# Two-layer transformer trunk with differential and latent attention and adaptive norms

A Trainium2 kernel in Tile, and a series of changes to it. Each change is traced through the code, then its result is given.

The kernel runs 1024 tokens of width 1024 through two attention layers of eight heads each, splitting the fp32 operands of its large products into high and low F32R parts so that TensorE forms products as sums of partial products. Each head is processed as eight tiles of 128 rows: scores go to PSUM, V takes the row maximum, S applies `Exp`, the probabilities are transposed into `pt` tiles, and `pv` accumulates them against the values. Work for later tiles is queued by tile number in `prep`, `post` and `due`, while streams of projection matmuls fill the gaps on PE. In the last head of a layer, `Pre.step` already starts the output projection of the first two token tiles in the two `acc` banks, which `out_proj` then completes. Tile supplies semaphores and slots; `behind`, `in_turn`, `pin` and `pin_last` add ordering between instructions of one engine.

## The inputs

The reference program's inputs, by name, type and shape:

~~~text
x: float32 [1, 1024, 1024]
c: float32 [1, 1024]
positions: int32 [1, 1024]
ada_w0: float32 [1024, 3072]
ada_b0: float32 [3072]
norm_g0: float32 [1024]
w_in0: float32 [1024, 4096]
lam_q1: float32 [64]
lam_k1: float32 [64]
lam_q2: float32 [64]
lam_k2: float32 [64]
subln_g: float32 [128]
w_out0: float32 [1024, 1024]
ada_w1: float32 [1024, 3072]
ada_b1: float32 [3072]
norm_g1: float32 [1024]
w_in1: float32 [1024, 1728]
q_a_norm_g: float32 [384]
w_q_b: float32 [384, 1536]
kv_a_norm_g: float32 [256]
w_kv_b: float32 [256, 2048]
w_out1: float32 [1024, 1024]
final_norm_g: float32 [1024]
~~~

## The kernel

This version passes the check below. Parts that the changes do not touch are left out, as marked.

~~~python
import math
from contextlib import ExitStack, nullcontext
import numpy as np
import concourse.bass as bass
import concourse.tile as tile
from concourse import mybir
from concourse._compat import with_exitstack
from concourse.masks import make_identity
F32 = mybir.dt.float32
F32R = mybir.dt.float32r
I32 = mybir.dt.int32
BF16 = mybir.dt.bfloat16
AF = mybir.ActivationFunctionType
ALU = mybir.AluOpType
AX = mybir.AxisListType
PSUM = bass.MemoryType.PSUM
DRAM = bass.MemoryType.DRAM
P = 128
D = 1024
T = 1024
NT = T // P
KT = D // P
HF = 512
NH = 8
QL = 384
KVL = 256
EPS = 1e-6
_W = [("norm_g0", KT), ("ada_bsh0", KT), ("ada_bsc0", KT), ("norm_g1", KT), ("ada_bsh1", KT),
      ("ada_bsc1", KT), ("subln_g", 1), ("q_a_norm_g", 3), ("kv_a_norm_g", 2), ("inv", 1), ("ada_bg0", KT), ("ada_bg1", KT)]
VEC, NVEC = {}, 0
# ... lines 31 to 33 left out
DEF = 7
ROT = 3
# ... lines 36 to 39 left out
V1_BUF = (0, 1, 0, 1, 0, 1, 1, 1)
SPL1 = 2
Z_PRE = 16
V_LATE = 6
MODS = (2, 2, 2, 2, 3, 2, 0, 0)
QA_V = 16
V_IN = 4
V1_AT = ((2, 4), (3, 4), (0, 6), (0, 6))
OT1_AT = 5
NORM_AT = 4
PRE0 = (0, 0, 0, 0, 0, 0, 1, 1, 1, 2, 1)
PRE1 = (0,0,0,0,0,0,1,1,1,1,1)
OW0 = (3, 4)
OP0 = (6, 4)
OW1 = (2, 4)
OP1 = (12, 4)
LAST = [(((0, 1, 2, 3), 0, HF),), (((0, 1), 0, HF), ((2,), 0, HF), ((3,), 0, 256), ((3,), 256, HF))]
Z_LAST = 4
FILL7 = ((0, 1, 1, 1, 1, 0),) * 4
G_WAIT = 3
G_LATE = 3
G1_AT = 7
VB = (2, 5)
WV1 = 6
ADA_B = 6
WARM_X = (4, 6, 6, 10)
WARM_H = 12
WARM_C = 32
X1_AT = 6
HL_V = (0, 1)
SPLIT_AT = 4
PV_AT = 6
FACTOR_AT = (1, 3, 3)
Q_CHUNK = 6
HOLD = 5
SIN_AT = 1
SKEW1 = 3
X_ACT0 = (0, 2)
X_CUT = 256
FIN_LAG = 1
SKEW = 1
GUARD = 2.0 ** 40
FMAX = 3.4028e38
# ... lines 83 to 85 left out
def f32v(ap):
    return ap.bitcast(F32)
@with_exitstack
def trunk(ctx: ExitStack, tc: tile.TileContext, A, out):
    nc = tc.nc
    SP, PE, V, S, G = nc.sync, nc.tensor, nc.vector, nc.scalar, nc.gpsimd
    def pool(stack, name, bufs=1, side="left", space=None):
        kw = dict(name=name, bufs=bufs, reuse_waits="tile")
        if space is not None:
            kw["space"] = space
            if space == DRAM:
                kw.pop("reuse_waits")
        else:
            kw["side"] = side
        return stack.enter_context(tc.tile_pool(**kw))
# ... lines 101 to 104 left out
    NB = {}
# ... lines 106 to 114 left out
    def bank(tag, name, shape=None):
        nonlocal turn
        if tag == "acc":
            turn += 1
            if (turn - 1) % (2 + NB.get("accx", 0)) < 2:
                return psa.tile([P, HF], F32, name=name, tag="acc", bufs=2)
            tag = "accx"
        return ps.tile(shape or [P, HF], F32, name=name, tag=tag, bufs=NB[tag])
    dr = pool(ctx, "dr", bufs=1, space=DRAM)
    wst = pool(ctx, "wst", side="right")
    vS = [[dr.tile([4, 2, P, 2, 4, P], F32, name=f"vS{l}_{f}") for f in range(2)] for l in range(2)]
    oS = [dr.tile([NH, 2, 2, P, HF], F32, name=f"oS{l}") for l in range(2)]
    x1S = dr.tile([NT, P, D], F32, name="x1S")
    zS = dr.tile([NH, 2, P, HF], F32, name="zS")
    gateS = [dr.tile([D], F32, name=f"gateS{l}") for l in range(2)]
    ident = const.tile([P, P], F32, name="ident")
    make_identity(nc, ident)
    ones = const.tile([P, P], F32, name="ones")
    V.memset(ones, 1.0)
    cosT = const.tile([P, T], F32, name="cosT")
    sinT = const.tile([P, T], F32, name="sinT")
    vec = const.tile([P, NVEC], F32, name="vec")
    SP.dma_start(vec, A["vec"])
    def part(name):
        lo, n = VEC[name]
        return vec[:, lo : lo + n]
    mods = []
    for l in range(2):
        a_ = const.tile([P, KT], F32, name=f"moda{l}")
        b_ = const.tile([P, KT], F32, name=f"modb{l}")
        mods.append((part(f"norm_g{l}"), part(f"ada_bsh{l}"), part(f"ada_bsc{l}"), a_, b_))
    g8 = const.tile([P, 1], F32, name="g8")
    V.tensor_scalar(g8, part("subln_g"), 0.5 * (1.0 - LAM0) * math.sqrt(P) / GUARD, None, op0=ALU.mult)
    qag, kvg, inv = part("q_a_norm_g"), part("kv_a_norm_g"), part("inv")
    neglam = const.tile([P, 1], F32, name="neglam")
    mhalf = const.tile([P, 4], F32, name="mhalf")
    V.memset(mhalf, -0.5)
    def rsqrt(w, n):
        y = sm.tile([P, n], F32, name="rq_y")
        G.tensor_tensor(out=y, in0=w, in1=mhalf[:, :n], op=ALU.pow)
        return y
    def rsqrt8k(w):
        y, u = sm.tile([P, 1], F32, name="rq_y"), sm.tile([P, 1], F32, name="rq_t")
# ... lines 158 to 164 left out
    def pin_last(ins):
        return tc.keep_in_program_order(ins) if closing[0] else ins
    def pin(ins):
        return tc.keep_in_program_order(ins) if pinned[0] else ins
# ... lines 169 to 174 left out
    mk = {}
    def behind(eng):
        return tc.issue_after(mk[eng]) if eng in mk else nullcontext()
    def in_turn(ins):
        return tc.keep_in_program_order(ins) if mk else ins
    def load_strip(srcs, nks, wp=None, pair_of=None):
        return split_strip(fetch_strip(srcs, nks), wp, pair_of)
    def fetch_strip(srcs, nks, held=None):
        raws = []
        for src, nk in zip(srcs, nks):
            raw = wst.tile([P, HF], F32, name="wraw", tag="wraw", bufs=2)
# ... lines 186 to 198 left out
    def split_raw(raw, nk, wp=None, pair_of=None, lo_on=None):
# ... lines 200 to 203 left out
        else:
            h_ = (wp or wst).tile([P, HF], F32R, name="wh", tag="whl", bufs=4 if wp else 6)
            l_ = (wp or wst).tile([P, HF], F32R, name="wl", tag="whl", bufs=4 if wp else 6)
# ... lines 207 to 252 left out
        def __init__(self):
            self.q = []
        def add(self, *entries):
            self.q += entries
# ... lines 257 to 261 left out
        def flush(self):
            while self.q:
                self.tick()
    side = Side()
    class Stream:
        def __init__(self, gen):
            self.gen = gen
            self.count = 0
# ... lines 270 to 275 left out
    def rope(rp, acc, half, scale, eng=G):
        cs = slice(half * HF, half * HF + HF)
        raw = rp.tile([P, HF], F32, name="rp_raw", tag="rp", bufs=6)
        sw = rp.tile([P, HF], F32, name="rp_sw", tag="rp", bufs=6)
        r = rp.tile([P, HF], F32, name="rp_r", tag="rp", bufs=6)
# ... lines 281 to 286 left out
        r_ = eng.tensor_mul(r, raw, cosT[:, cs])
        if eng is G:
            in_turn(r_)
        def rot():
            in_turn(G.tensor_mul(sw, sw, sinT[:, cs]))
        def fin():
            with behind("V"):
                V.tensor_add(r, r, sw)
            return r
        return rot, fin
    def stack_k(t, r):
        with behind("S"):
            S.copy(t[0:64, 0, :], r[0:64])
            S.copy(t[64:128, 1, :], r[64:128])
        in_turn(G.tensor_sub(t[64:128, 0, :], r[0:64], f32v(t[0:64, 0, :])))
        in_turn(G.tensor_sub(t[0:64, 1, :], r[64:128], f32v(t[64:128, 1, :])))
    def stack_q(qa, qb, r):
        with behind("S"):
            S.copy(qa[0:64, 0, :], r[0:64])
            S.copy(qa[64:128, 1, :], r[64:128])
        in_turn(G.tensor_sub(qb[0:64, 0, :], r[0:64], f32v(qa[0:64, 0, :])))
        in_turn(G.tensor_sub(qb[64:128, 1, :], r[64:128], f32v(qa[64:128, 1, :])))
        for t in (qa, qb):
            SP.dma_start(f32v(t[64:128, 0, :]), f32v(t[0:64, 0, :]))
            SP.dma_start(f32v(t[0:64, 1, :]), f32v(t[64:128, 1, :]))
    def store_v(l, sp, acc, tt, fh, tag="vst", bufs=None):
        v = sp.tile([P, 2, HF], F32R, name="v_hl", tag=tag, bufs=bufs or VB[l])
        ins = S.copy(v[:, 0, :], acc).ins, V.tensor_sub(v[:, 1, :], acc, f32v(v[:, 0, :])).ins
        th, tl = tt // 4, tt % 4
        store_v.last = SP.dma_start(
            vS[l][fh][:, th, :, :, tl, :].rearrange("h p l d -> p l h d"),
            f32v(v).rearrange("p l (h d) -> p l h d", h=4),
        ).ins
        return ins
    def load_v(vp, l, h, ths=range(2)):
        vt = []
        for th in ths:
            t = vp.tile([P, 2, 4, P], F32R, name="vt", tag="vt", bufs=3)
            SP.dma_start(f32v(t), vS[l][h // 4][h % 4, th])
            vt.append(t)
        return vt
    def transpose_p(p, pth, ptl, t, kh):
        tr = bank("tr", "tr", [P, 4, P])
        for j in range(4):
# ... lines 331 to 336 left out
        mk["V"] = V.tensor_sub(ptl[kh][:, :, dst], tr, f32v(pth[kh][:, :, dst])).ins
    def pv(o_, vt, pth, ptl, kh):
        for j in range(4):
            mm3(o_, vt[kh][:, 0, j, :], vt[kh][:, 1, j, :], pth[kh][:, j, :], ptl[kh][:, j, :], kh + j == 0, kh * 4 + j == NT - 1)
    def alloc_pt(ap_):
        pth = [ap_.tile([P, 4, 2 * P], F32R, name="pth", tag="pt", bufs=8 if ap_ is not a0b else 6) for _ in range(2)]
        ptl = [ap_.tile([P, 4, 2 * P], F32R, name="ptl", tag="pt", bufs=8 if ap_ is not a0b else 6) for _ in range(2)]
        return pth, ptl
    def softmax_part(ap_, s_ps, zs, bufs=3):
        nm = sm.tile([P, 1], F32, name="nm")
        mk["V"] = V.reduce_max(nm, s_ps, axis=AX.X, negate=True).ins
        e = ap_.tile([P, T], F32, name="e", tag="e", bufs=bufs) if ap_ else s_ps
        with tc.issue_after(mk.pop("H")) if "H" in mk else nullcontext():
            ex = S.activation(e, s_ps, AF.Exp, bias=nm, scale=1.0, accum_out=zs)
            pin_last(ex)
            mk["S"] = ex.ins
        return e
    def bcast_rows(sp, y, tag, bufs):
        d_ = dr.tile([HF], F32, name="bc_d", tag="bcd", bufs=4)
        SP.dma_start(d_.rearrange("(p t) -> p t", p=P), y)
        b = sp.tile([P, HF], F32, name="bc_s", tag=tag, bufs=bufs)
        SP.dma_start(b, d_[None, :].to_broadcast([P, HF]))
        return b, b.rearrange("p (q t) -> p t q", t=4)
    def t3(ap_):
        return ap_.rearrange("p (t q) -> p t q", t=4)
    def mod_load(src, mp, nb, tag="ada"):
        w = mp.tile([P, D], F32, name="ada", tag=tag, bufs=nb)
        SP.dma_start(w, src)
        return w
    def load_c(pl):
        c1 = pl.tile([P, D], F32, name="c1", tag="xt", bufs=6)
        SP.dma_start(c1[0:1, :], A["c"])
        return c1
    def spread_c(pl, c1):
        th = pl.tile([P, D], F32, name="cth", tag="xt", bufs=6)
# ... lines 372 to 378 left out
    def mod_dot(w, bias, acc, c_):
        return V.tensor_tensor_reduce(out=w, in0=w, in1=c_, scale=0.5, scalar=bias, op0=ALU.mult, op1=ALU.add, accum_out=acc)
# ... lines 381 to 386 left out
    def gen_gate(l, load, c2):
        gcol = sm.tile([P, KT], F32, name="gcol", tag="gcol", bufs=1)
# ... lines 389 to 402 left out
    def inv_rms(ss, n):
        inv_rms.last = V.tensor_scalar(ss, ss, 1.0 / D, EPS, op0=ALU.mult, op1=ALU.add).ins
        return rsqrt(ss, n)
# ... lines 406 to 414 left out
    def h_chunk(l, xn4, k, dst, hp, sub=G, wide=False, act=False, f32=None):
# ... lines 416 to 426 left out
        tmp = f32.rearrange("p (j q) -> p j q", j=4) if f32 is not None else hp.tile([P, n, P], F32, name="h32", tag="h32", bufs=2)
# ... lines 428 to 435 left out
    h0 = [[(Hp.tile([P, HF], F32R, name=f"h0h{k}_{f}"), Hp.tile([P, HF], F32R, name=f"h0l{k}_{f}")) for f in range(2)] for k in range(KT)]
# ... lines 437 to 442 left out
    def load_x(half):
        xs = []
        for j in range(4):
            if half == 1 and j > 1:
                xs.append([wp.tile([P, HF], F32, name="xth", tag="rp", bufs=6) for _ in range(2)])
            else:
                xs.append([p1.tile([P, D], F32, name="xt", tag="xt", bufs=6)])
# ... lines 450 to 453 left out
    def sq_x(xs, on_act=range(4), ss=None):
        if ss is None:
            ss = sm.tile([P, 4], F32, name="xss")[:, : len(xs)]
        for j, x_ in enumerate(xs):
            for i, piece in enumerate(x_):
                dst = ss[:, j : j + 1] if i == 0 else sm.tile([P, 1], F32, name="xs2")
                if j in on_act:
                    junk = p1.tile([P, D], BF16, name="junk", tag="junk", bufs=1)
                    with tc.issue_after(silu[0]):
                        S.activation(junk[:, : piece.shape[1]], piece, AF.Square, accum_out=dst)
                else:
                    junk = p1.tile([P, D], BF16, name="junk2", tag="h32", bufs=2)
# ... lines 466 to 470 left out
    def fetch_wv(src):
        raw = p1b.tile([P, HF], F32, name="wvr", tag="wvr", bufs=2)
        SP.dma_start(raw, src)
        return raw
    def load_wv(src, eng=G):
        return split_wv(fetch_wv(src), eng)
    def split_wv(raw, eng=G):
        h_ = p1b.tile([P, HF], F32R, name="wvh", tag="wv", bufs=16)
        l_ = p1b.tile([P, HF], F32R, name="wvl", tag="wv", bufs=16)
# ... lines 480 to 483 left out
    def ada0(j):
        return [mod_load(A["ada_ss0"][j, i], p1, ADA_B) for i in range(2)]
    nil = sm.tile([P, 1], F32, name="nil")
# ... lines 487 to 499 left out
    c2 = p1b.tile([P, D], F32, name="c2")
    y0 = [inv_rms(sq_x(xs0[:3], X_ACT0), 3)]
    ss3 = [sm.tile([P, 1], F32, name=f"xs3{i}") for i in range(2)]
    with tc.issue_after(silu[0]):
        S.activation(p1.tile([P, D], BF16, name="junk", tag="junk", bufs=1)[:, :HF], xs0[3][0][:, :HF], AF.Square, accum_out=ss3[0])
    junk3 = p1.tile([P, D], BF16, name="junk2", tag="h32", bufs=2)
# ... lines 506 to 512 left out
    tabS = [dr.tile([4, 32, 256], F32, name=f"tabS{i}") for i in range(3)]
    def angles():
        ang = p1.tile([P, 256], F32, name="ang", tag="rot", bufs=3)
        kk = p1.tile([P, 256], F32, name="kk", tag="rot", bufs=3)
        V.tensor_copy(ang, posi)
        V.tensor_scalar(ang, ang, inv[:, 0:1], None, op0=ALU.mult)
        MAGIC = float(1.5 * 2 ** 23)
# ... lines 520 to 522 left out
        PI = float(np.float32(3.1415925))
# ... lines 524 to 529 left out
    def sines(ang, kk):
        nsin = p1.tile([P, 256], F32, name="nsin", tag="h32", bufs=2)
# ... lines 532 to 544 left out
    def idle_turns(n):
        for i in range(n):
            tc.keep_in_program_order(PE.transpose(vacc[3][:, (i % 4) * P : (i % 4 + 1) * P], ident, ident))
    wv0, wk0, QF = [], [[], []], []
    def ada_pair():
        t = p1.tile([P, 2, HF], F32R, name="wq0", tag="ada", bufs=ADA_B)
        return t[:, 0, :], t[:, 1, :]
# ... lines 552 to 558 left out
    def split_wk(raw):
        for d_, w_ in zip(wk0, split_strip(raw)):
            d_ += w_
    for k in range(-1, KT + SKEW):
# ... lines 563 to 582 left out
        if k == 2:
            posi = p1.tile([P, 256], I32, name="posi", tag="rot", bufs=3)
# ... lines 585 to 617 left out
    ss1 = sm.tile([P, 4], F32, name="xss")
# ... lines 619 to 674 left out
    KS, QS, GZ = {}, {}, {}
    def k_done(h):
        def f(acc, half):
            rot, fin = rope(wp, acc, half, 1.0, G if h else V)
            def g():
                t = a0a.tile([P, 2, HF], F32R, name="ks", tag="ks", bufs=4)
                stack_k(t, fin())
                KS.setdefault(h, [None, None])[half] = t
            side.add(*[None] * ROT, rot, *[None] * (DEF - 1 - ROT), g)
        return f
    def q_done(h):
        def f(acc, half):
            rot, fin = rope(wp, acc, half, SC0, G if h else V)
            def g():
                qa = a0a.tile([P, 2, HF], F32R, name="qa", tag="qs", bufs=4)
                qb = a0a.tile([P, 2, HF], F32R, name="qb", tag="qs", bufs=4)
                stack_q(qa, qb, fin())
                QS.setdefault(h, [None, None])[half] = qa, qb
            side.add(*[None] * ROT, rot, *[None] * (DEF - 1 - ROT), g)
        return f
    def silu_gate(tp, acc):
        th = tp.tile([P, HF], F32, name="zth", tag="rp", bufs=6)
        gz = wst.tile([P, HF], F32, name="gz", tag="gz", bufs=3)
# ... lines 698 to 701 left out
        def f(acc, half):
            GZ.setdefault(h, [None, None])[half] = silu_gate(wp, acc)
        return f
    held = []
    def strip0(kind, h):
        srcs = [A["w_s0"][kind, h, f] for f in range(2)]
        return lambda: fetch_strip(srcs, [4, 4], held if (kind, h) == (0, 1) else None)
# ... lines 709 to 729 left out
    lam4 = p1b.tile([P, 4, 64], F32, name="lam4", tag="lam", bufs=1)
    SP.dma_start(lam4, A["lam"].to_broadcast([P, 4, 64]))
    lp = sm.tile([P, 2], F32, name="lp")
# ... lines 733 to 744 left out
    def q_tile(h, half, ti, zz, ep, mid=lambda i: None):
        ql = slice(ti * P, (ti + 1) * P)
        zs = [zz[:, ti : ti + 1], sm.tile([P, 1], F32, name="z1")]
# ... lines 748 to 764 left out
    for tt in range(8):
        if tt == V_LATE:
            psum("ps2", sc=2, tr=1, pv=1)
            zz0 = sm.tile([P, 4], F32, name="zz")
# ... lines 769 to 783 left out
    a0b = pool(st2b, "a0b")
    def finish(o, y, l, h, half, dst, ap_, dgs):
        if dst is None:
            b, rb = bcast_rows(ap_, y, "osq", 2 if l else 4)
            def scale():
                in_turn(G.tensor_mul(t3(o), t3(o), rb))
                hooks.append(split)
            def split():
                with behind("S"):
                    S.copy(b.bitcast(F32R), o)
                in_turn(G.tensor_sub(o.bitcast(F32R), o, b))
                SP.dma_start(oS[l][h, half, 0], b)
                SP.dma_start(oS[l][h, half, 1], o)
            if l == 0 and (h, half) >= (NH - 2, 1):
                hooks.append(lambda: hooks.append(scale))
            else:
                hooks.append(scale)
            return
        rb = bank("m", "rb")
        for j in range(4):
            js = slice(j * P, (j + 1) * P)
            V.tensor_scalar(dgs[:, js], ident, y[:, j : j + 1], None, op0=ALU.mult)
            PE.matmul(rb[:, js], ones, dgs[:, js], start=True, stop=True)
        V.tensor_mul(o, o, rb)
        hi, lo = dst
        S.copy(hi, o)
        V.tensor_sub(lo, o, f32v(hi))
    def head_out(o_, o, sq):
        S.activation(sq, o_, AF.Square, scale=1.0 / GUARD)
        S.mul(o, o_, g8[:, 0:1])
    def subln(o, sq, zz, half, h, dst):
        if dst is None:
            in_turn(G.tensor_mul(o, o, GZ[h][half]))
        else:
            V.tensor_mul(o, o, GZ[h][half])
        def rest():
            pt = bank("acc" if dst is None else "tr", "ssq")
            for j in range(4):
                PE.matmul(pt[:, j : j + 1], sq[:, j * P : (j + 1) * P], ones[:, 0:1], start=True, stop=True)
            w = sm.tile([P, 4], F32, name="sl_w")
            fin = sm.tile([P, 4], F32, name="sl_f")
            V.tensor_mul(fin, zz, zz)
            V.scalar_tensor_tensor(out=w, in0=fin, scalar=P * EPS / GUARD ** 2, in1=pt[:, 0:4], op0=ALU.mult, op1=ALU.add)
            V.scalar_tensor_tensor(out=fin, in0=fin, scalar=FMAX / GUARD ** 2, in1=w, op0=ALU.mult, op1=ALU.is_ge)
            V.tensor_scalar(w, w, 3.0e38, None, op0=ALU.min)
            y = rsqrt(w, 4)
            in_turn(G.tensor_mul(y, y, fin))
            finish(o, y, 0, h, half, dst, a0b if dst is None else None, sq)
        if dst is None and h < NH - 1:
            hooks.append(rest)
        else:
            rest()
    class Tail:
        def __init__(self, qp, t, e, zz, c):
            self.qp, self.t, self.e, self.zz, self.c = qp, t, e, zz, c
            self.mate = tails[1]
        def turn(self, kh):
            if kh == 0:
                self.pt = alloc_pt(self.c["pt"]) if self.t == 0 else self.mate.pt
                self.mate = None
            transpose_p(self.e, *self.pt, self.t, kh)
        def pv(self, kh):
            c, qp = self.c, self.qp
            if self.t == 0:
                return
            half = qp // 2
            if "vt" not in c:
                c["vt"] = load_v(c["vp"], c["l"], c["h"])
            if kh == 0 and half not in c["o_"]:
                c["o_"][half] = [bank("pv", "pv"), 2]
                c["open"](half)
            cs = slice((qp % 2) * 256, (qp % 2) * 256 + 256)
            o_ = c["o_"][half]
            pv(o_[0][:, cs], c["vt"], *self.pt, kh)
            if kh == 1:
                o_[1] -= 1
                if not o_[1]:
                    c["close"](half, o_[0], self.zz)
    class Mate(Tail):
        def __init__(self, qp, c):
            self.qp, self.t, self.c, self.zz = qp, 1, c, c["zz"]
            self.store = dr.tile([2, P, D], F32, name="pS", tag="pS", bufs=3)
            self.done = False
        def move(self, t, e):
            eT = self.c["pool"].tile([P, D], F32, name="eT", tag="eT", bufs=self.c["nT"])
            mk["V"] = V.transpose(eT.rearrange("p (c k j) -> p c k j", c=4, j=32), e.rearrange("p (k c i) -> p c k i", c=4, i=32)).ins
            mk["SP"] = SP.dma_start(self.store[t], eT).ins
        def fetch(self):
            self.raw = self.c["pool"].tile([P, 2, 4, 256], F32, name="pr", tag="pr", bufs=1)
            src = self.store.rearrange("t (a i) (c r) -> c i t a r", a=4, c=4)
            for c_ in range(4):
                mk["SP"] = SP.dma_start(self.raw[c_ * 32 : c_ * 32 + 32], src[c_]).ins
        def views(self, kh):
            return self.raw.rearrange("p t a (k j) -> p k (t a) j", j=32)[:, kh * 4 : kh * 4 + 4], [
                x_[kh].rearrange("p k (a j) -> p k a j", j=32) for x_ in self.pt]
        def high(self):
            self.pt = alloc_pt(self.c["pt"])
            for kh in range(2):
                r, (hi, _) = self.views(kh)
                with behind("S"):
                    cp = S.copy(hi, r)
                    pin_last(cp)
                    last = cp.ins
            mk["S"] = last
            if closing[0]:
                self.low(G)
            else:
                mk["H"] = last
        def low(self, eng=V):
            if eng is V and self.done:
                return
            self.done = True
            for kh in range(2):
                r, (hi, lo) = self.views(kh)
                if eng is G:
                    in_turn(G.tensor_sub(lo, r, f32v(hi)))
                else:
                    with behind("V"):
                        V.tensor_sub(lo, r, f32v(hi))
    tails, hooks = [None, None], []
    now, prep, post, due = [0], {}, {}, {}
    def begin():
        for f in prep.pop(now[0], ()):
            f()
    def settle(e, tail, mate, t, qp, ctx_, late):
        n = now[0]
        def load(th):
            ctx_.setdefault("vt", []).extend(load_v(ctx_["vp"], ctx_["l"], ctx_["h"], (th,)))
        if not t and qp == 0:
            prep.setdefault(n + 1, []).append(lambda: load(0))
            prep.setdefault(n + (2 if late else 4), []).insert(0, lambda: load(1))
        if mate:
            mate.move(t, e)
            if t:
                prep.setdefault(n + 2, []).append(mate.fetch)
                post.setdefault(n + SPLIT_AT, []).append(mate.high)
                post.setdefault(n + SPLIT_AT + 1, []).append(mate.low)
                due.setdefault(n + PV_AT, []).extend([lambda: mate.pv(0), lambda: mate.pv(1)])
        elif t and not (late and qp == 3):
            due.setdefault(n + (3 if late and qp == 0 else 2), []).extend([lambda: tail.pv(0), lambda: tail.pv(1)])
    def after_scores(fill, i, between=False):
        todo_ = due.pop(now[0], [])
        new = hooks[:]
        if between and todo_:
            todo_.pop(0)()
        if tails[1]:
            tails[1].turn(0)
        fill(i)
        for j in range(max(2, len(todo_))):
            if todo_:
                todo_.pop(0)()
            if j < 2:
                fill(i + 1 + j)
        for f in new:
            hooks.remove(f)
            f()
# ... lines 940 to 952 left out
    def attn0(h, fills, extra=None, late=None):
        def close(half, o_, zz):
            if late and half == 1:
                ctx_["late"] = late(o_, zz)
                return
            o = a0b.tile([P, HF], F32, name="o", tag="o", bufs=2)
            sq = a0b.tile([P, HF], F32, name="osq", tag="osq", bufs=4)
            head_out(o_, o, sq)
            subln(o, sq, zz, half, h, None)
        ctx_ = dict(pool=a0b, vp=a0b, pt=a0b, l=0, h=h, open=lambda half: None, close=close, o_={})
        for qp in range(4):
            half = qp // 2
            if qp % 2 == 0:
                zz = ctx_["zz"] = first.pop(0) if first else sm.tile([P, 4], F32, name="zz")
            for t in range(2):
                fl = fills(qp * 2 + t)
                def fill(i):
                    if fl[i]:
                        stream0.step(fl[i])
                def mid(c):
                    if c == 0:
                        fill(0)
                        if tails[0]:
                            tails[0].turn(1)
                        fill(1)
# ... lines 978 to 994 left out
        if late:
            run_tails(lambda i: extra(8 + i))
            while hooks:
                hooks.pop(0)()
            return ctx_["late"]
    for h in range(NH - 1):
        attn0(h, lambda i: FILL0[i])
    def load_ot(dst, src):
        for part_, src_ in zip(dst, src):
            SP.dma_start(f32v(part_), src_)
    class OutW:
        def __init__(self, l, pre, npre, nraw):
            self.l, self.pre, self.npre, self.nraw, self.late, self.nlate = l, pre, npre, nraw, None, 0
            self.gb = pre.tile([P, D], F32, name="gb", tag="gb", bufs=1)
            SP.dma_start(self.gb, gateS[l][None, :].to_broadcast([P, D]))
        def fetch(self, f, h):
            raw = self.pre.tile([P, HF], F32, name="wor", tag="wor", bufs=self.nraw)
            SP.dma_start(raw, A[f"w_out{self.l}"][f, h])
            return raw
        def load(self, f, h, spare=False):
            return self.split(self.fetch(f, h), h, spare)
        def split(self, raw, h, spare=False):
# ... lines 1017 to 1021 left out
            hi = wpool.tile([P, HF], F32R, name="woh", tag=tag, bufs=nb)
            lo = wpool.tile([P, HF], F32R, name="wol", tag=tag, bufs=nb)
# ... lines 1024 to 1026 left out
            return hi, lo
    def mm_o(acc, OT, W, h, gi, i, n=slice(0, HF)):
        oh, ol = OT[h][gi]
        c_ = slice(i * P, (i + 1) * P)
        mm3(acc[:, n], oh[:, c_], ol[:, c_], W[h][0][:, n], W[h][1][:, n], h == 0, h == NH - 1)
    class Pre:
        def __init__(self, OT, W0):
            self.OT, self.W0, self.accs, self.n = OT, W0, [], 0
        def step(self):
# ... lines 1036 to 1040 left out
    def out_proj(OT, ow, W0, pre, wpool, xpool, nlate, nx, xsrc, tile_done, group_done):
        nonlocal turn
        ow.late, ow.nlate = wpool, nlate
        for gi in range(2):
            fulls = []
            for i in range(4):
                full = xpool.tile([P, D], F32, name="xfull", tag="xfull", bufs=nx)
                SP.dma_start(full, xsrc[gi * 4 + i])
                fulls.append(full)
            for f in range(2):
                fs = slice(f * HF, (f + 1) * HF)
                first = gi == f == 0
                accs = list(pre.accs) if first else []
                if first:
                    turn = len(accs)
                accs += [bank("acc", "oacc") for _ in range(4 - len(accs))]
                W = []
                for h in range(NH):
                    W.append(W0[h] if first and h < len(W0) else ow.load(f, h))
                last = gi == 1 and f == 1
                def resid(i, a=0, b=HF, acc=None):
                    y = wpool.tile([P, HF], F32, name="oy", tag="oy", bufs=2)
                    cs = slice(f * HF + a, f * HF + b)
                    V.tensor_mul(y[:, a:b], (acc or accs[i])[:, a:b], ow.gb[:, cs])
                    add = V.tensor_add(fulls[i][:, cs], fulls[i][:, cs], y[:, a:b])
                    tile_done(gi * 4 + i, fulls[i], cs.start, cs.stop, add)
                if last:
                    for tiles, a, b in LAST[ow.l]:
                        part = None
                        if a:
                            part = bank("acc", "oaccb")
                        for h in range(NH):
                            for i in tiles:
                                mm_o(part or accs[i], OT, W, h, gi, i, slice(a, b))
                            if h % 2 or len(tiles) == 4:
                                side.tick()
                        for i in tiles:
                            resid(i, a, b, part)
                else:
                    for h in range(NH):
                        for i in range(2 if first and h < pre.n else 0, 4):
                            mm_o(accs[i], OT, W, h, gi, i)
                        side.tick()
                    for i in range(4):
                        resid(i)
            group_done(gi, fulls)
    stX, stO = ExitStack(), ExitStack()
    xp = None
    def xt2k(name):
        return xp.tile([P, HF], F32R, name=name, tag="x", bufs=16)
    def pair(pl, name):
        return pl.tile([P, HF], F32R, name=name + "h"), pl.tile([P, HF], F32R, name=name + "l")
    def extra0(i):
# ... lines 1094 to 1096 left out
        if i == Z_LAST:
# ... lines 1098 to 1101 left out
            xp = pool(stX, "xp", side="right")
            OT.extend([(xt2k("oth0"), xt2k("otl0")), None] for _ in range(NH))
            op = pool(stO, "OT0", side="right")
            for h in EARLY:
                OT[h][1] = pair(op, f"ot{h}_")
            o7.append(op.tile([P, HF], F32, name="o7"))
            o7.append(op.tile([P, HF], F32, name="sq7"))
            pw = pool(stO, "pw0", side="right")
            ow = OutW(0, pw, *OW0)
            ot = [lambda h=h: load_ot(OT[h][0], [oS[0][h, 0, i] for i in range(2)]) for h in range(NH - 1)]
            todo.extend(pre_plan(ot, ow, OW0[0], W0))
        for _ in range(-(-len(todo) // max(1, 7 - i))):
            todo.pop(0)()
        for _ in range(PRE0[i]):
            pre0.step()
    def pre_plan(ot, ow, npre, W0):
        plan, raws = [], []
        for h in range(len(ot) + 2):
            if h < len(ot):
                plan.append(ot[h])
            if h < npre + 3:
                plan.append(lambda h=h: raws.append(ow.fetch(0, h)))
            if 2 <= h < npre + 5:
                plan.append(lambda h=h - 2: W0.append(ow.split(raws[h], h, h >= npre)))
        return plan
    EARLY = (0, 1, 2, NH - 1)
    OT, W0, o7, todo, ow = [], [], [], [], None
# ... lines 1129 to 1140 left out
    KP = [kpp.tile([P, HF], F32R, name=f"kps{f}") for f in range(2)]
# ... lines 1142 to 1151 left out
    ss1 = [sm.tile([P, 4], F32, name="ss1") for _ in range(2)]
    def done0(tt, full, a, b, add):
# ... lines 1154 to 1156 left out
        junk = p3.tile([P, D], BF16, name="tjunk", tag="tjunk", bufs=1)
        S.activation(junk, full, AF.Square, accum_out=ss1[tt // 4][:, tt % 4 : tt % 4 + 1])
    w4, h1f = [], {}
    def strip1(i, wpool=None):
        return load_strip([A["w_s1"][i, f] for f in range(2)], [4, 4], wpool)
    def group0(gi, fulls):
# ... lines 1163 to 1171 left out
        if gi == 0:
            side.add(lambda: w4.append(strip1(0)), None, lambda: w4.append(strip1(6, h1p)))
    ot = [lambda h=h: load_ot(OT[h][1], [oS[0][h, 1, i] for i in range(2)]) for h in range(NH - 1)]
    side.add(None, None, *ot[:3], tail0, *ot[3:])
    out_proj(OT, ow, W0, pre0, p3, p3x, *OP0, [A["x"][tt] for tt in range(NT)], done0, group0)
    st3.close()
    stO.close()
    stC = ExitStack()
    up = pool(stC, "u", side="right")
    def ut(name, spare=False, dt=F32R):
        return up.tile([P, HF], dt, name=name, tag="us" if spare else "u", bufs=4 if spare else 12)
    def uv(name, dt=F32R):
        return ub.tile([P, HF], dt, name=name, tag="u", bufs=8)
    TC = {}
# ... lines 1186 to 1193 left out
    def rpt(name, dt=F32):
        return wp.tile([P, HF], dt, name=name, tag="rp", bufs=6)
    def kp_half(half, acc):
        rot, fin = rope(wp, acc, half, 1.0)
        def g():
            rot()
            r = fin()
            hi = rpt("kp_h", F32R)
            S.copy(hi, r)
            S.copy(KP[half][0:64], r[0:64])
            V.tensor_sub(KP[half][64:128], r[64:128], f32v(hi[64:128]))
        return g
    def h1q(q, half):
        return [h1[4 * q + k][half] for k in range(4)]
    def split_t(n, k, t, dst):
        TC.setdefault(n, {})[k] = dst
        S.copy(dst[0], t)
        V.tensor_sub(dst[1], t, f32v(dst[0]))
    def tmp4(name):
        return p4.tile([P, HF], F32, name=name, tag="zraw", bufs=6)
    def combos():
# ... lines 1215 to 1218 left out
        for k in range(4):
# ... lines 1220 to 1234 left out
            split_t(4, k, t4, [pl.tile([P, HF], F32R, name="t4" + x_, tag=tag, bufs=4) for x_ in "hl"])
# ... lines 1236 to 1241 left out
    def run_norms():
        for f in norms[:]:
            norms.remove(f)
            f()
    def run_half(w, half, consume, at={}):
        for k, _ in enumerate(gen_half(w, h1, half, consume)):
            side.tick()
# ... lines 1249 to 1254 left out
        def part():
            for a, b in zip((hi, lo), split_raw(*raws.pop(0))):
                a += b
        return (hi, lo), {0: part, 5: part}
    def lora(n, dst, gvec, width, raw, part, lag):
        craw = [[None, None] for _ in range(n)]
        sums = [None, None]
        def put(i, half, acc):
# ... lines 1263 to 1265 left out
            if i == 0:
                sums[half] = pv1.tile([P, HF], F32, name="csum", tag="csum", bufs=2)
# ... lines 1268 to 1277 left out
        def norm(half):
# ... lines 1279 to 1281 left out
            wv = sm.tile([P, 4], F32, name="c_w")
            V.tensor_scalar(wv, pt[:, 0, 0:4], 1.0 / width, EPS, op0=ALU.mult, op1=ALU.add)
            y = rsqrt(wv, 4)
            rb = wp.tile([P, HF], F32, name="rb", tag="rp", bufs=6)
            def spread():
                tr = bank("tr", "rbp", [P, 4, P])
                for j in range(4):
                    PE.transpose(tr[:, j, :], y[:, j : j + 1].to_broadcast([P, P]), ident)
                S.copy(t3(rb), tr)
                scale()
# ... lines 1292 to 1308 left out
    CK, CQ = [[None, None] for _ in range(2)], [[None, None] for _ in range(3)]
    ckput = lora(2, CK, kvg, KVL, lambda: pv1.tile([P, HF], F32, name="craw", tag="wv1", bufs=4), lambda: ckp.tile([P, HF], F32R, name="ck", tag="ck", bufs=8), 1)
    def z_put(h, half):
        return lambda acc: SP.dma_start(zS[h, half], silu_gate(wp, acc))
# ... lines 1313 to 1332 left out
    def z_fetch(p):
        for m, f in ((0, 0), (0, 1), (1, 0), (1, 1)):
            raw = p4.tile([P, HF], F32, name="zraw", tag="zraw", bufs=6)
            SP.dma_start(raw, A["w_s1"][6 + 2 * p + m, f])
            zraw.append(raw)
    def z_weights():
        for _ in range(1, NH // 2):
# ... lines 1340 to 1342 left out
            s1 = p4.tile([P, HF], F32, name="zs1", tag="zraw", bufs=6)
# ... lines 1344 to 1353 left out
    def gate_out(h, half, c_, dst):
        th = wst.tile([P, HF], F32, name="zth", tag="gz", bufs=3)
# ... lines 1356 to 1402 left out
    def load_wk(fh):
        for k in range(2):
            raw = wst.tile([P, HF], F32, name="wvr", tag="wraw", bufs=2)
            SP.dma_start(raw, A["w_v1"][k, fh])
            h_, l_ = [pv1.tile([P, HF], F32R, name="wv" + x_, tag="wv1", bufs=4) if fh else ut("wv" + x_, True) for x_ in "hl"]
# ... lines 1408 to 1417 left out
    def late_z(i):
        run_norms()
# ... lines 1420 to 1434 left out
    gcol1 = sm.tile([P, KT], F32, name="gcol", tag="gcol", bufs=1)
# ... lines 1436 to 1474 left out
    def qn_done(h):
        def f(acc, half):
            hi, lo = xt2k("qn_h"), xt2k("qn_l")
            with behind("S"):
                S.mul(hi, acc, SC1)
            V.scalar_tensor_tensor(out=lo, in0=acc, scalar=SC1, in1=f32v(hi), op0=ALU.mult, op1=ALU.subtract)
            QN.setdefault(h, [None, None])[half] = (hi, lo)
        return f
    def qp_done(h):
        def f(acc, half):
            rot, fin = rope(wp, acc, half, SC1)
            def g():
                qa = ap.tile([P, 2, HF], F32R, name="qpa", tag="qps", bufs=4)
                qb = ap.tile([P, 2, HF], F32R, name="qpb", tag="qps", bufs=4)
                stack_q(qa, qb, fin())
                QP.setdefault(h, [None, None])[half] = qa, qb
            side.add(None, rot, *[None] * DEF1)
            if h and half:
                late_qp.append(g)
            elif half:
                post.setdefault(now[0], []).append(g)
            else:
                side.add(g)
        return f
    def strip_l1(name, i, nk):
        return lambda: fetch_strip([A[name][i]], [nk])
# ... lines 1501 to 1511 left out
    def scores1(h, half, ti, zz, mid=None):
        c = h % 2
        ql = slice(ti * P, (ti + 1) * P)
        s_ps = bank("sc", "s1", [P, T])
        qh, qlo = QN[h][half]
        qa, qb = QP[h - c][half]
        ops = [
            (qh[:, ql], lambda kc: KN[h][kc][0]),
            (qh[:, ql], lambda kc: KN[h][kc][1]),
            (qlo[:, ql], lambda kc: KN[h][kc][0]),
            (qa[:, c, ql], lambda kc: KP[kc]),
            (qb[:, c, ql], lambda kc: KP[kc]),
        ]
        for i, (lhs, rhs) in enumerate(ops):
            for kc in range(2):
                pin(PE.matmul(s_ps[:, kc * HF : (kc + 1) * HF], lhs, rhs(kc), start=i == 0, stop=i == 4))
            if i == SPL1 and tails[0]:
                tails[0].turn(1)
# ... lines 1530 to 1533 left out
    def attn1(h, fills, extra=None, late=None):
        def open_(half):
            if late or half not in ctx_["gz"]:
                ctx_["gz"][half] = wst.tile([P, HF], F32, name="gz1", tag="gz", bufs=3)
                SP.dma_start(ctx_["gz"][half], zS[h, half])
        def factor(half, zz):
            n = now[0]
            gz = ctx_["gz"][half] = wst.tile([P, HF], F32, name="gz1", tag="gz", bufs=3)
            SP.dma_start(gz, zS[h, half])
            d_ = dr.tile([HF], F32, name="bc_d", tag="bcd", bufs=4)
            b = ap2.tile([P, HF], F32, name="bc_s", tag="osq", bufs=2)
            def out_():
                V.reciprocal(zz, zz)
                SP.dma_start(d_.rearrange("(p t) -> p t", p=P), zz)
            def in_():
                with behind("SP"):
                    SP.dma_start(b, d_[None, :].to_broadcast([P, HF]))
            def mul():
                in_turn(G.tensor_mul(t3(gz), t3(gz), b.rearrange("p (q t) -> p t q", t=4)))
# ... lines 1553 to 1555 left out
        def close(half, o_, zz):
            if late and half == 1:
                ctx_["late"] = late(o_, zz, ctx_["gz"][half])
                return
            o = ap2.tile([P, HF], F32, name="o1", tag="o", bufs=2)
            V.scalar_tensor_tensor(out=o, in0=o_, scalar=0.5, in1=ctx_["gz"][half], op0=ALU.mult, op1=ALU.mult)
            if late:
                V.reciprocal(zz, zz)
                finish(o, zz, 1, h, half, None, ap2, None)
                return
            b = ctx_["b"].pop(half)
            def split():
                with behind("S"):
                    S.copy(b.bitcast(F32R), o)
                in_turn(G.tensor_sub(o.bitcast(F32R), o, b))
                prep.setdefault(now[0] + 2, []).append(put)
            def put():
                for i, x_ in enumerate((b, o)):
                    with behind("SP"):
                        SP.dma_start(oS[1][h, half, i], x_)
            hooks.append(split)
        ctx_ = dict(pool=ap2, vp=ap, pt=apt, l=1, h=h, open=open_, close=close, nT=2, o_={}, gz={}, b={})
        for qp in range(4):
            half = qp // 2
            if qp % 2 == 0:
                zz = ctx_["zz"] = first1.pop(0) if first1 else sm.tile([P, 4], F32, name="zz1")
# ... lines 1582 to 1585 left out
                def fill(i):
                    if fl[i]:
                        stream1.step(fl[i])
# ... lines 1589 to 1636 left out
    zz0 = sm.tile([P, 4], F32, name="zz1")
    def v1_next(i):
        if i in V1_MID:
            v1_tile(v1_left[0], 1, *v1_buf[V1_BUF[v1_left.pop(0)]])
# ... lines 1641 to 1649 left out
    for h in range(NH - 1):
        attn1(h, lambda i: FILL1[i], lambda i: next(gate1, None))
        while late_qp:
            late_qp.pop(0)()
        stream1.step(sum(steps1[: h + 2]) - stream1.count)
    assert next(gate1, 0) == 0
# ... lines 1656 to 1660 left out
    o7 = [op.tile([P, HF], F32, name="o17"), op.tile([P, HF], F32, name="dg17")]
    pw = pool(stO, "pw1", side="right")
    ow = OutW(1, pw, *OW1)
    W0 = []
    pre1 = Pre(OT1, W0)
    ot = [lambda h=h: load_ot(OT1[h][0], [oS[1][h, 0, i] for i in range(2)]) for h in range(NH - 1)]
    todo = pre_plan(ot, ow, OW1[0], W0)
    def extra1(i):
        for _ in range(-(-len(todo) // max(1, 7 - i))):
            todo.pop(0)()
        for _ in range(PRE1[i]):
            pre1.step()
    def late1(o_, zz, gz):
        o, dgs = o7
        V.scalar_tensor_tensor(out=o, in0=o_, scalar=0.5, in1=gz, op0=ALU.mult, op1=ALU.mult)
        def f():
            V.reciprocal(zz, zz)
            finish(o, zz, 1, NH - 1, 1, OT1[NH - 1][1], None, dgs)
        return f
    closing[0] = True
    tail1 = attn1(NH - 1, lambda i: (0, 0, 0, 0), extra1, late1)
    pinned[0] = closing[0] = False
    assert not prep and not post and not due
    mk.clear()
# ... lines 1685 to 1692 left out
    fg = p6.tile([P, D], F32, name="fg")
# ... lines 1694 to 1696 left out
    w_ = [p6.tile([P, 1], F32, name=f"tw{tt}") for tt in range(NT)]
    def done1(tt, full, a, b, add):
        ss = sm.tile([P, 1], F32, name="tss")
        junk = p6.tile([P, HF], BF16, name="tjunk", tag="tjunk", bufs=1)
# ... lines 1701 to 1712 left out
            def second():
                V.scalar_tensor_tensor(out=full[:, HF:], in0=full[:, HF:], scalar=y, in1=fg[:, HF:], op0=ALU.mult, op1=ALU.mult)
                SP.dma_start(out[tt][:, HF:], full[:, HF:])
# ... lines 1716 to 1726 left out
_ROPE_INV = (10000.0 ** (-np.arange(32) / 32)).astype(np.float32)
def layout(inputs):
    I = {k: np.asarray(v) for k, v in inputs.items()}
    ca = np.ascontiguousarray
    A = {}
    def cols(v, n):
        return ca(v.reshape(n, P).T)
    def strips(w, nk):
        n = w.shape[1] // P
        return ca(w.reshape(nk, P, n, P).transpose(2, 1, 0, 3)).reshape(n, P, nk * P)
    def half_strips(w):
        n = w.shape[1] // P
        return ca(w.reshape(2, 4, P, n, P).transpose(3, 0, 2, 1, 4)).reshape(n, 2, P, HF)
    def kf(w):
        nk = w.shape[0] // P
        return ca(w.reshape(nk, P, 2, HF).transpose(0, 2, 1, 3))
# ... lines 1743 to 1765 left out
    small["inv"] = ca(np.tile(_ROPE_INV, 4).reshape(P, 1))
# ... lines 1767 to 1778 left out
def kernel(**inputs):
# ... lines 1780 to 1782 left out
    A = layout(inputs)
    arrays, aps = {}, {}
    for name, a in A.items():
        arrays[f"in_{name}"] = a
        aps[name] = nc.dram_tensor(f"in_{name}", a.shape, mybir.dt.from_np(a.dtype), kind="ExternalInput").ap()
    out = nc.dram_tensor("out_y", (NT, P, D), F32, kind="ExternalOutput").ap()
# ... lines 1789 to 1793 left out
~~~

## The check

Each version is built for the chip and then run in the instruction-level simulator with its race detector on. The run must end, and the outputs must be finite and agree with the reference within bounds. A version can fail by a data race (a PSUM bank conflict among them), a semaphore race, a deadlock, NaN or inf, wrong values, a read of memory that it has not written, or a refusal by the build. The simulator fills memory that was never written with NaN and refuses most reads of bytes that still belong to an earlier tile. Tile gives a tile its slot at its first write; tiles of one tag take their slots in the order in which the code first writes them, while other ready work may be reordered; a deadlock over slots is found when the kernel is built.

## Change 1, to the kernel above

~~~diff
--- before.py
+++ after.py
@@ -895,7 +895,7 @@
             self.done = True
             for kh in range(2):
                 r, (hi, lo) = self.views(kh)
-                if eng is G:
+                if eng is G and kh == 0:
                     in_turn(G.tensor_sub(lo, r, f32v(hi)))
                 else:
                     with behind("V"):
~~~

In `Mate.low` called with `G`, only the `kh == 0` subtraction stays on `G`; the `kh == 1` subtraction is issued on `V` under `behind("V")`. Two things are to be checked: whether both halves of `ptl` are written exactly once before `mate.pv` reads them, and whether the edge from `mk["V"]` closes no cycle with the order that `pin_last` and `in_turn` keep during `closing`.

During `closing`, `high` allocates `self.pt`, copies both `hi` halves on S and calls `self.low(G)`. That call sets `self.done = True` and loops twice: `kh` = 0 writes `ptl[0]` on G, and `kh` = 1 falls to the `else` and writes `ptl[1]` on V. The `mate.low` queued at `n + SPLIT_AT + 1` arrives with `eng` V, meets `if eng is V and self.done` and returns. Outside `closing`, only that queued call writes, both halves on V. The writes are traced in tile n+4 or n+5, and `mate.pv` is due at `n + PV_AT`, tile n+6. Each half is written once, ahead of its readers.

`behind("V")` adds an edge from `mk["V"]`, an instruction already traced, to the new subtraction. The subtraction also waits for the S copies of `hi`, traced just before it. `pin_last` and `in_turn` keep S and G work in program order, which is trace order. Every one of these edges leads from an earlier traced instruction to a later one, so they close no cycle.

Verdict: it passes the check.

Result: the version passed the check.

## Change 2, to the kernel above

~~~diff
--- before.py
+++ after.py
@@ -48,7 +48,8 @@
 OT1_AT = 5
 NORM_AT = 4
 PRE0 = (0, 0, 0, 0, 0, 0, 1, 1, 1, 2, 1)
-PRE1 = (0,0,0,0,0,0,1,1,1,1,1)
+PRE1 = (0, 0, 1, 0, 0, 0, 0, 1, 1, 1, 1)
+PLAN1 = (1, 0, 3, 6, 2, 5, 9, 4, 8, 7)
 OW0 = (3, 4)
 OP0 = (6, 4)
 OW1 = (2, 4)
~~~

The change moves one `Pre.step` of the last layer-1 head from `i = 6` to `i = 2` in `PRE1`, and defines a tuple `PLAN1`. Two things are to be checked: whether `W0[0]` and `OT1[0][0]` have been filled when `pre1.step` first runs, and whether no other tile needs the `acc` banks that `pre1` then holds until `out_proj`.

`pre_plan` with `OW1[0]` = 2 yields seven loads, five fetches and five splits, 17 entries, and `todo` keeps that order. `extra1` pops 3 of 17 at `i` = 0, 3 of 14 at 1 and 3 of 11 at 2. Entry 0 loads `OT1[0][0]`, entry 1 fetches head 0's weights and entry 6 appends `W0[0]`. All nine pops precede the `pre1.step()` of `i` = 2. The other four steps come at `i` = 7 to 10, after `todo` has emptied at 6. Every step finds its operands.

`psa` gives `acc` two slots, which `pre1` now holds from `i` = 2. The last head gets fills `(0, 0, 0, 0)`, so `if fl[i]` steps no stream. Its scores use `sc`, its transposes `tr`, its products `pv`. `finish` for half 0 has `dst` None and returns before `bank("m", "rb")`; half 1 uses `m`. The Trainium skill's PSUM page limits `first_mm` to its own bank, so the partial sums survive until `out_proj`.

Verdict: it passes the check.

Result: the version passed the check.

## Change 3, on top of change 1

This one passes the check and is taken as given; later changes start from it.

~~~diff
--- before.py
+++ after.py
@@ -48,7 +48,8 @@
 OT1_AT = 5
 NORM_AT = 4
 PRE0 = (0, 0, 0, 0, 0, 0, 1, 1, 1, 2, 1)
-PRE1 = (0,0,0,0,0,0,1,1,1,1,1)
+PRE1 = (0, 0, 1, 0, 0, 0, 1, 1, 1, 0, 1)
+PLAN1 = (1, 0, 3, 6, 2, 5, 9, 4, 8, 7)
 OW0 = (3, 4)
 OP0 = (6, 4)
 OW1 = (2, 4)
@@ -68,6 +69,7 @@
 X1_AT = 6
 HL_V = (0, 1)
 SPLIT_AT = 4
+SWAP_AT = 2
 PV_AT = 6
 FACTOR_AT = (1, 3, 3)
 Q_CHUNK = 6
@@ -300,15 +302,21 @@
             S.copy(t[64:128, 1, :], r[64:128])
         in_turn(G.tensor_sub(t[64:128, 0, :], r[0:64], f32v(t[0:64, 0, :])))
         in_turn(G.tensor_sub(t[0:64, 1, :], r[64:128], f32v(t[64:128, 1, :])))
-    def stack_q(qa, qb, r):
+    def stack_q(qa, qb, r, slot=None):
         with behind("S"):
             S.copy(qa[0:64, 0, :], r[0:64])
             S.copy(qa[64:128, 1, :], r[64:128])
         in_turn(G.tensor_sub(qb[0:64, 0, :], r[0:64], f32v(qa[0:64, 0, :])))
         in_turn(G.tensor_sub(qb[64:128, 1, :], r[64:128], f32v(qa[64:128, 1, :])))
-        for t in (qa, qb):
-            SP.dma_start(f32v(t[64:128, 0, :]), f32v(t[0:64, 0, :]))
-            SP.dma_start(f32v(t[0:64, 1, :]), f32v(t[64:128, 1, :]))
+        def swap():
+            for t in (qa, qb):
+                for to, at, c in ((slice(64, 128), slice(0, 64), 0), (slice(0, 64), slice(64, 128), 1)):
+                    with behind("SP") if slot is not None else nullcontext():
+                        SP.dma_start(f32v(t[to, c, :]), f32v(t[at, c, :]))
+        if slot is None:
+            swap()
+        else:
+            prep.setdefault(slot, []).append(swap)
     def store_v(l, sp, acc, tt, fh, tag="vst", bufs=None):
         v = sp.tile([P, 2, HF], F32R, name="v_hl", tag=tag, bufs=bufs or VB[l])
         ins = S.copy(v[:, 0, :], acc).ins, V.tensor_sub(v[:, 1, :], acc, f32v(v[:, 0, :])).ins
@@ -918,7 +926,7 @@
                 prep.setdefault(n + 2, []).append(mate.fetch)
                 post.setdefault(n + SPLIT_AT, []).append(mate.high)
                 post.setdefault(n + SPLIT_AT + 1, []).append(mate.low)
-                due.setdefault(n + PV_AT, []).extend([lambda: mate.pv(0), lambda: mate.pv(1)])
+                due.setdefault(n + PV_AT + (qp == 0 and ctx_["h"] == NH - 2), []).extend([lambda: mate.pv(0), lambda: mate.pv(1)])
         elif t and not (late and qp == 3):
             due.setdefault(n + (3 if late and qp == 0 else 2), []).extend([lambda: tail.pv(0), lambda: tail.pv(1)])
     def after_scores(fill, i, between=False):
@@ -1486,7 +1494,7 @@
             def g():
                 qa = ap.tile([P, 2, HF], F32R, name="qpa", tag="qps", bufs=4)
                 qb = ap.tile([P, 2, HF], F32R, name="qpb", tag="qps", bufs=4)
-                stack_q(qa, qb, fin())
+                stack_q(qa, qb, fin(), now[0] + (1 if half else SWAP_AT) if h else None)
                 QP.setdefault(h, [None, None])[half] = qa, qb
             side.add(None, rot, *[None] * DEF1)
             if h and half:
@@ -1665,6 +1673,7 @@
     pre1 = Pre(OT1, W0)
     ot = [lambda h=h: load_ot(OT1[h][0], [oS[1][h, 0, i] for i in range(2)]) for h in range(NH - 1)]
     todo = pre_plan(ot, ow, OW1[0], W0)
+    todo = [todo[i] for i in PLAN1] + todo[len(PLAN1):]
     def extra1(i):
         for _ in range(-(-len(todo) // max(1, 7 - i))):
             todo.pop(0)()
~~~

## Change 4, on top of change 3

~~~diff
--- before.py
+++ after.py
@@ -47,8 +47,9 @@
 V1_AT = ((2, 4), (3, 4), (0, 6), (0, 6))
 OT1_AT = 5
 NORM_AT = 4
-PRE0 = (0, 0, 0, 0, 0, 0, 1, 1, 1, 2, 1)
-PRE1 = (0, 0, 1, 0, 0, 0, 1, 1, 1, 0, 1)
+PRE0 = (0, 0, 0, 0, 1, 1, 1, 0, 1, 1, 1)
+PLAN0 = (1, 3, 0, 5, 6, 2, 9, 8, 11, 4, 12, 7, 14, 15, 10, 17, 13, 18, 16, 19)
+PRE1 = (0, 0, 1, 0, 0, 0, 1, 1, 1, 1, 0)
 PLAN1 = (1, 0, 3, 6, 2, 5, 9, 4, 8, 7)
 OW0 = (3, 4)
 OP0 = (6, 4)
@@ -819,6 +820,7 @@
     def head_out(o_, o, sq):
         S.activation(sq, o_, AF.Square, scale=1.0 / GUARD)
         S.mul(o, o_, g8[:, 0:1])
+    ends = []
     def subln(o, sq, zz, half, h, dst):
         if dst is None:
             in_turn(G.tensor_mul(o, o, GZ[h][half]))
@@ -836,7 +838,10 @@
             V.tensor_scalar(w, w, 3.0e38, None, op0=ALU.min)
             y = rsqrt(w, 4)
             in_turn(G.tensor_mul(y, y, fin))
-            finish(o, y, 0, h, half, dst, a0b if dst is None else None, sq)
+            if dst is None:
+                finish(o, y, 0, h, half, None, a0b, sq)
+            else:
+                ends.append(lambda: finish(o, y, 0, h, half, dst, None, sq))
         if dst is None and h < NH - 1:
             hooks.append(rest)
         else:
@@ -871,7 +876,7 @@
         def __init__(self, qp, c):
             self.qp, self.t, self.c, self.zz = qp, 1, c, c["zz"]
             self.store = dr.tile([2, P, D], F32, name="pS", tag="pS", bufs=3)
-            self.done = False
+            self.onG = int(c["h"] == NH - 2)
         def move(self, t, e):
             eT = self.c["pool"].tile([P, D], F32, name="eT", tag="eT", bufs=self.c["nT"])
             mk["V"] = V.transpose(eT.rearrange("p (c k j) -> p c k j", c=4, j=32), e.rearrange("p (k c i) -> p c k i", c=4, i=32)).ins
@@ -885,30 +890,29 @@
             return self.raw.rearrange("p t a (k j) -> p k (t a) j", j=32)[:, kh * 4 : kh * 4 + 4], [
                 x_[kh].rearrange("p k (a j) -> p k a j", j=32) for x_ in self.pt]
         def high(self):
+            if closing[0]:
+                swing.append(self.spread)
+            else:
+                self.spread()
+        def spread(self):
             self.pt = alloc_pt(self.c["pt"])
             for kh in range(2):
-                r, (hi, _) = self.views(kh)
+                r, (hi, lo) = self.views(kh)
                 with behind("S"):
                     cp = S.copy(hi, r)
                     pin_last(cp)
                     last = cp.ins
+                if kh < self.onG:
+                    in_turn(G.tensor_sub(lo, r, f32v(hi)))
             mk["S"] = last
-            if closing[0]:
-                self.low(G)
-            else:
+            if not closing[0]:
                 mk["H"] = last
-        def low(self, eng=V):
-            if eng is V and self.done:
-                return
-            self.done = True
-            for kh in range(2):
+        def low(self):
+            for kh in range(self.onG, 2):
                 r, (hi, lo) = self.views(kh)
-                if eng is G and kh == 0:
-                    in_turn(G.tensor_sub(lo, r, f32v(hi)))
-                else:
-                    with behind("V"):
-                        V.tensor_sub(lo, r, f32v(hi))
-    tails, hooks = [None, None], []
+                with behind("V"):
+                    V.tensor_sub(lo, r, f32v(hi))
+    tails, hooks, swing = [None, None], [], []
     now, prep, post, due = [0], {}, {}, {}
     def begin():
         for f in prep.pop(now[0], ()):
@@ -1014,7 +1018,8 @@
         def __init__(self, l, pre, npre, nraw):
             self.l, self.pre, self.npre, self.nraw, self.late, self.nlate = l, pre, npre, nraw, None, 0
             self.gb = pre.tile([P, D], F32, name="gb", tag="gb", bufs=1)
-            SP.dma_start(self.gb, gateS[l][None, :].to_broadcast([P, D]))
+        def gate(self):
+            SP.dma_start(self.gb, gateS[self.l][None, :].to_broadcast([P, D]))
         def fetch(self, f, h):
             raw = self.pre.tile([P, HF], F32, name="wor", tag="wor", bufs=self.nraw)
             SP.dma_start(raw, A[f"w_out{self.l}"][f, h])
@@ -1117,7 +1122,8 @@
             pw = pool(stO, "pw0", side="right")
             ow = OutW(0, pw, *OW0)
             ot = [lambda h=h: load_ot(OT[h][0], [oS[0][h, 0, i] for i in range(2)]) for h in range(NH - 1)]
-            todo.extend(pre_plan(ot, ow, OW0[0], W0))
+            plan = pre_plan(ot, ow, OW0[0], W0) + [ow.gate]
+            todo.extend(plan[j] for j in PLAN0)
         for _ in range(-(-len(todo) // max(1, 7 - i))):
             todo.pop(0)()
         for _ in range(PRE0[i]):
@@ -1180,7 +1186,7 @@
         if gi == 0:
             side.add(lambda: w4.append(strip1(0)), None, lambda: w4.append(strip1(6, h1p)))
     ot = [lambda h=h: load_ot(OT[h][1], [oS[0][h, 1, i] for i in range(2)]) for h in range(NH - 1)]
-    side.add(None, None, *ot[:3], tail0, *ot[3:])
+    side.add(None, None, ot[0], tail0, *ot[1:3], lambda: ends.pop()(), *ot[3:])
     out_proj(OT, ow, W0, pre0, p3, p3x, *OP0, [A["x"][tt] for tt in range(NT)], done0, group0)
     st3.close()
     stO.close()
@@ -1533,8 +1539,11 @@
         for i, (lhs, rhs) in enumerate(ops):
             for kc in range(2):
                 pin(PE.matmul(s_ps[:, kc * HF : (kc + 1) * HF], lhs, rhs(kc), start=i == 0, stop=i == 4))
-            if i == SPL1 and tails[0]:
-                tails[0].turn(1)
+            if i == SPL1:
+                if tails[0]:
+                    tails[0].turn(1)
+                while swing:
+                    swing.pop(0)()
             if mid:
                 mid(i)
         return softmax_part(ap, s_ps, zz[:, ti : ti + 1], 2)
@@ -1669,6 +1678,7 @@
     o7 = [op.tile([P, HF], F32, name="o17"), op.tile([P, HF], F32, name="dg17")]
     pw = pool(stO, "pw1", side="right")
     ow = OutW(1, pw, *OW1)
+    ow.gate()
     W0 = []
     pre1 = Pre(OT1, W0)
     ot = [lambda h=h: load_ot(OT1[h][0], [oS[1][h, 0, i] for i in range(2)]) for h in range(NH - 1)]
~~~

The change starts layer-0 `Pre` steps at `i = 4`, reorders that plan by `PLAN0`, postpones the last `finish` through `ends`, and runs `Mate.spread` from `swing` inside `scores1` during `closing`. Two things are to be checked: whether each queued `spread` is traced before `low` and `mate.pv` use `self.pt`, and whether `ssq` of the last head's first half can get an `acc` bank while `pre0` holds its own.

`high` runs at `n + SPLIT_AT`, `low` at `n + SPLIT_AT + 1` and `mate.pv` at `n + PV_AT` or later: tiles n+4, n+5, and n+6 or n+7. `scores1` empties `swing` at `i == SPL1`, and while tiles still run scores, one such pass lies between the same point of tiles n+4 and n+5. `spread` therefore sets `self.pt` first.

Tag `acc` has two slots, and `psum("ps2", sc=2, tr=1, pv=1)` adds no `accx`. With `PRE0[4]` = 1, `pre0` takes both slots in tile 4. The second tile of `qp` = 1 is tile 3; its `pv` is due two tiles later, in tile 5, and closes half 0. `subln` has `dst` None and `h` = `NH - 1`, so it calls `rest()` at once, and `bank("acc" if dst is None else "tr", "ssq")` asks for a third `acc` tile.

`pre0`'s banks are released by `resid`, after `mm_o` with `h` = 7 and `gi` = 0. That product needs head 7's normalised first half. `finish` scales that half by `y`, computed from `ssq`. So `ssq` waits for banks that wait for `ssq`: a deadlock over two slots.

Verdict: it deadlocks.

Result: the version deadlocked.

~~~text
DeadlockException: Deadlock detected!
Tile wraw_7836 (needed by I-7837, InstDMACopy from kernel.py::190) is waiting for a slot of tag 'wraw' (without tag= or offset=, a tile's tag is its name) of pool 'wst' (bufs=2); all of that tag's slots are held by wraw_7800, wraw_7802.
Tile ssq_6858 (needed by I-6859, InstMatmult from kernel.py::832) is waiting for a slot of tag 'acc' of pool 'psacc' (bufs=2); all of that tag's slots are held by oacc_6782, oacc_6783.
Tile wor_7152 (needed by I-7153, InstDMACopy from kernel.py::1025) is waiting for a slot of tag 'wor' (without tag= or offset=, a tile's tag is its name) of pool 'pw0' (bufs=4); all of that tag's slots are held by wor_6770, wor_6880, wor_6882, wor_6892.
If the tiles on a line above must be live at the same time, raise bufs= for their tag or give some of them another tag.
[cut]
~~~
